# Final output rows: sample rows gathered into two PSUM banks and one buffer, with semaphore counts and stores renumbered to match

A Trainium2 kernel in raw Bass, reviewed for correctness before it was run.

## The reference

~~~python
import functools
import jax, jax.numpy as jnp
from jax import lax
import numpy as np
D_MODEL = 1024
BATCH = 1
SEQ = 1024
DEPTH = 2
DEC_BATCH = 8
DEC_SEQ = 8
PAST_LEN = 1024
PAGE_SIZE = 128
N_EVEN = (DEPTH + 1) // 2
N_ODD = DEPTH // 2
H_A = 8
HD_A = 64
W_A = H_A * HD_A
H_B = 8
BW_B = 64
W_B = H_B * BW_B
CONV_B = 4
C_LRU = 8.0
H_C = 8
CW_C = 128
W_C = H_C * CW_C
CHUNK = 128
D_FF = 3 * D_MODEL
CONV_F = 3
Q_BLOCK = 128
EPS = 1e-6
D_IN_EVEN = 3 * W_A + 2 * W_B
kernel_name = "stickbreak_rglru_chunkmlp_convffn_step"
def rmsnorm(x, g):
    xf = x.astype(jnp.float32)
    y = xf * lax.rsqrt(jnp.mean(xf * xf, axis=-1, keepdims=True) + EPS)
    return (y * g.astype(jnp.float32)).astype(x.dtype)
def causal_dwconv(x, buf, w, b):
    width = w.shape[0]
    t = x.shape[1]
    xp = jnp.concatenate([buf.astype(x.dtype), x], axis=1)
    y = b
    for j in range(width):
        y = y + w[j] * xp[:, j:j + t]
    return y, xp[:, xp.shape[1] - (width - 1):]
def sb_attend(q, k, v, bias, q_pos, k_pos):
    z = (jnp.einsum('bqhd,bkhd->bhqk', q, k).astype(jnp.float32) * (HD_A ** -0.5)
         + bias.astype(jnp.float32)[None, :, None, None])
    causal = k_pos[None, :] < q_pos[:, None]
    log_keep = jnp.where(causal, jax.nn.log_sigmoid(-z), 0.0)
    log_after = lax.cumsum(log_keep, axis=3, reverse=True) - log_keep
    w = jnp.where(causal, jnp.exp(jax.nn.log_sigmoid(z) + log_after), 0.0)
    return jnp.einsum('bhqk,bkhd->bqhd', w.astype(v.dtype), v)
def sb_prompt(q, k, v, bias):
    b, t, h, d = q.shape
    nb = t // Q_BLOCK
    qb = jnp.moveaxis(q.reshape(b, nb, Q_BLOCK, h, d), 1, 0)
    qpos = jnp.arange(t, dtype=jnp.int32).reshape(nb, Q_BLOCK)
    kpos = jnp.arange(t, dtype=jnp.int32)
    ob = lax.map(lambda a: sb_attend(a[0], k, v, bias, a[1], kpos), (qb, qpos))
    return jnp.moveaxis(ob, 0, 1).reshape(b, t, h, d)
def sb_cached(q, k, v, bias, k_past, v_past):
    past = k_past.shape[1]
    t = q.shape[1]
    k_all = jnp.concatenate([k_past.astype(k.dtype), k], axis=1)
    v_all = jnp.concatenate([v_past.astype(v.dtype), v], axis=1)
    q_pos = past + jnp.arange(t, dtype=jnp.int32)
    k_pos = jnp.arange(past + t, dtype=jnp.int32)
    return sb_attend(q, k_all, v_all, bias, q_pos, k_pos)
def _lin_combine(prev, nxt):
    a1, b1 = prev
    a2, b2 = nxt
    return a1 * a2, a2 * b1 + b2
def rglru(xc, h0, w_r, b_r, w_i, b_i, lam):
    b, t, _ = xc.shape
    xf = xc.astype(jnp.float32).reshape(b, t, H_B, BW_B)
    r = jax.nn.sigmoid(jnp.einsum('bthc,hcd->bthd', xf, w_r.astype(jnp.float32)) + b_r)
    i = jax.nn.sigmoid(jnp.einsum('bthc,hcd->bthd', xf, w_i.astype(jnp.float32)) + b_i)
    log_a = -C_LRU * r * jax.nn.softplus(-lam.astype(jnp.float32))
    a = jnp.exp(log_a).reshape(b, t, W_B)
    u = (jnp.sqrt(-jnp.expm1(2.0 * log_a)) * (i * xf)).reshape(b, t, W_B)
    u = u.at[:, 0].add(a[:, 0] * h0.astype(jnp.float32))
    _, h = lax.associative_scan(_lin_combine, (a, u), axis=1)
    return h.astype(xc.dtype), h[:, -1].astype(xc.dtype)
def even_mixer(xn, h0, conv_buf, attend, w_in, gq, gk, sb_bias, w_conv, b_conv, w_r, b_r, w_i, b_i, lam, w_out):
    b, t, _ = xn.shape
    proj = xn @ w_in
    q, k, v, xb, gb = jnp.split(proj, [W_A, 2 * W_A, 3 * W_A, 3 * W_A + W_B], axis=-1)
    q = rmsnorm(q.reshape(b, t, H_A, HD_A), gq)
    k = rmsnorm(k.reshape(b, t, H_A, HD_A), gk)
    v = v.reshape(b, t, H_A, HD_A)
    o_a = attend(q, k, v, sb_bias).reshape(b, t, W_A)
    xc, new_buf = causal_dwconv(xb, conv_buf, w_conv, b_conv)
    h, h_last = rglru(xc, h0, w_r, b_r, w_i, b_i, lam)
    o_b = h * jax.nn.gelu(gb)
    out = jnp.concatenate([o_a, o_b], axis=-1) @ w_out
    return out, k, v, h_last, new_buf
def chunk_mix(v, w_s, b_s):
    b, t, h, c = v.shape
    nc = -(-t // CHUNK)
    vp = jnp.pad(v, ((0, 0), (0, nc * CHUNK - t), (0, 0), (0, 0))).reshape(b, nc, CHUNK, h, c)
    w = w_s * jnp.tril(jnp.ones((CHUNK, CHUNK), w_s.dtype))
    o = jnp.einsum('hts,bnshc->bnthc', w, vp) + jnp.swapaxes(b_s, 0, 1)[:, :, None]
    return o.reshape(b, nc * CHUNK, h, c)[:, :t]
def odd_mixer(xn, w_in, gv, w_s, b_s, w_out):
    b, t, _ = xn.shape
    z = jax.nn.gelu(xn @ w_in)
    u, v = jnp.split(z, 2, axis=-1)
    v = rmsnorm(v.reshape(b, t, H_C, CW_C), gv.reshape(H_C, CW_C))
    vm = chunk_mix(v, w_s, b_s).reshape(b, t, W_C)
    return (u * vm) @ w_out, v.reshape(b, t, W_C)
def conv_ffn(xn, buf, w_g, w_u, w_c, b_c, w_d):
    g = xn @ w_g
    gc, new_buf = causal_dwconv(g, buf, w_c, b_c)
    return (jax.nn.gelu(gc) * (xn @ w_u)) @ w_d, new_buf
def setup_inputs(seed: int = 0) -> dict:
    key = jax.random.key(seed)
    ks = iter(jax.random.split(key, 48))
    f32 = jnp.float32
    def nrm(shape, scale):
        return jax.random.normal(next(ks), shape, f32) * scale
    n_pages = PAST_LEN // PAGE_SIZE
    n_used = DEC_BATCH * n_pages
    n_pool = (n_used * 5) // 4
    perm = jax.random.permutation(next(ks), n_pool)
    page_table = perm[:n_used].reshape(DEC_BATCH, n_pages).astype(jnp.int32)
    u = jax.random.uniform(next(ks), (N_EVEN, H_B, BW_B), f32, minval=0.9, maxval=0.999)
    sig = u ** (1.0 / C_LRU)
    lru_lambda = jnp.log(sig) - jnp.log1p(-sig)
    sb_bias = jax.random.uniform(next(ks), (N_EVEN, H_A), f32, minval=-8.0, maxval=-6.0)
    return {
        "x_prompt": nrm((BATCH, SEQ, D_MODEL), 1.0),
        "x_sample": nrm((DEC_BATCH, DEC_SEQ, D_MODEL), 1.0),
        "cache_k": nrm((N_EVEN, n_pool, PAGE_SIZE, H_A, HD_A), 1.0),
        "cache_v": nrm((N_EVEN, n_pool, PAGE_SIZE, H_A, HD_A), 1.0),
        "state_lru_h": nrm((N_EVEN, DEC_BATCH, W_B), 0.5),
        "state_lru_conv": nrm((N_EVEN, DEC_BATCH, CONV_B - 1, W_B), 1.0),
        "state_ffn_conv": nrm((DEPTH, DEC_BATCH, CONV_F - 1, D_FF), 1.0),
        "page_table": page_table,
        "g_mix": 1.0 + nrm((DEPTH, D_MODEL), 0.02),
        "g_ffn": 1.0 + nrm((DEPTH, D_MODEL), 0.02),
        "w_in_even": nrm((N_EVEN, D_MODEL, D_IN_EVEN), D_MODEL ** -0.5),
        "g_q": 1.0 + nrm((N_EVEN, HD_A), 0.02),
        "g_k": 1.0 + nrm((N_EVEN, HD_A), 0.02),
        "sb_bias": sb_bias,
        "w_conv_lru": nrm((N_EVEN, CONV_B, W_B), CONV_B ** -0.5),
        "b_conv_lru": nrm((N_EVEN, W_B), 0.02),
        "w_rgate": nrm((N_EVEN, H_B, BW_B, BW_B), BW_B ** -0.5),
        "b_rgate": nrm((N_EVEN, H_B, BW_B), 0.02),
        "w_igate": nrm((N_EVEN, H_B, BW_B, BW_B), BW_B ** -0.5),
        "b_igate": nrm((N_EVEN, H_B, BW_B), 0.02),
        "lru_lambda": lru_lambda,
        "w_out_even": nrm((N_EVEN, W_A + W_B, D_MODEL), (W_A + W_B) ** -0.5),
        "w_in_odd": nrm((N_ODD, D_MODEL, 2 * W_C), D_MODEL ** -0.5),
        "g_v": 1.0 + nrm((N_ODD, W_C), 0.02),
        "w_spatial": nrm((N_ODD, H_C, CHUNK, CHUNK), CHUNK ** -0.5),
        "b_spatial": 1.0 + nrm((N_ODD, H_C, CHUNK), 0.1),
        "w_out_odd": nrm((N_ODD, W_C, D_MODEL), W_C ** -0.5),
        "w_gate": nrm((DEPTH, D_MODEL, D_FF), D_MODEL ** -0.5),
        "w_up": nrm((DEPTH, D_MODEL, D_FF), D_MODEL ** -0.5),
        "w_ffn_conv": nrm((DEPTH, CONV_F, D_FF), CONV_F ** -0.5),
        "b_ffn_conv": nrm((DEPTH, D_FF), 0.02),
        "w_down": nrm((DEPTH, D_FF, D_MODEL), D_FF ** -0.5),
    }
def reference(x_prompt, x_sample, cache_k, cache_v, state_lru_h, state_lru_conv, state_ffn_conv, page_table,
              g_mix, g_ffn, w_in_even, g_q, g_k, sb_bias, w_conv_lru, b_conv_lru, w_rgate, b_rgate, w_igate, b_igate,
              lru_lambda, w_out_even, w_in_odd, g_v, w_spatial, b_spatial, w_out_odd,
              w_gate, w_up, w_ffn_conv, b_ffn_conv, w_down):
    bp, tp = x_prompt.shape[0], x_prompt.shape[1]
    bs = x_sample.shape[0]
    n_pages = page_table.shape[1]
    past = n_pages * PAGE_SIZE
    yp, ys = x_prompt, x_sample
    h0_p = jnp.zeros((bp, W_B), x_prompt.dtype)
    cbuf_p = jnp.zeros((bp, CONV_B - 1, W_B), x_prompt.dtype)
    fbuf_p = jnp.zeros((bp, CONV_F - 1, D_FF), x_prompt.dtype)
    last_chunk_start = ((tp - 1) // CHUNK) * CHUNK
    kp_l, vp_l, ks_l, vs_l, hp_l, hs_l, cp_l, cs_l = [], [], [], [], [], [], [], []
    chp_l, chs_l, fp_l, fs_l = [], [], [], []
    for l in range(DEPTH):
        if l % 2 == 0:
            e = l // 2
            ev = (w_in_even[e], g_q[e], g_k[e], sb_bias[e], w_conv_lru[e], b_conv_lru[e], w_rgate[e], b_rgate[e],
                  w_igate[e], b_igate[e], lru_lambda[e], w_out_even[e])
            k_past = cache_k[e][page_table].reshape(bs, past, H_A, HD_A)
            v_past = cache_v[e][page_table].reshape(bs, past, H_A, HD_A)
            attend_s = functools.partial(sb_cached, k_past=k_past, v_past=v_past)
            m_p, k_p, v_p, h_p, c_p = even_mixer(rmsnorm(yp, g_mix[l]), h0_p, cbuf_p, sb_prompt, *ev)
            m_s, k_s, v_s, h_s, c_s = even_mixer(rmsnorm(ys, g_mix[l]), state_lru_h[e], state_lru_conv[e],
                                                 attend_s, *ev)
            kp_l.append(k_p); vp_l.append(v_p); ks_l.append(k_s); vs_l.append(v_s)
            hp_l.append(h_p); hs_l.append(h_s); cp_l.append(c_p); cs_l.append(c_s)
        else:
            o = l // 2
            od = (w_in_odd[o], g_v[o], w_spatial[o], b_spatial[o], w_out_odd[o])
            m_p, vr_p = odd_mixer(rmsnorm(yp, g_mix[l]), *od)
            m_s, vr_s = odd_mixer(rmsnorm(ys, g_mix[l]), *od)
            chp_l.append(vr_p[:, last_chunk_start:]); chs_l.append(vr_s)
        yp = yp + m_p
        ys = ys + m_s
        fw = (w_gate[l], w_up[l], w_ffn_conv[l], b_ffn_conv[l], w_down[l])
        f_p, fb_p = conv_ffn(rmsnorm(yp, g_ffn[l]), fbuf_p, *fw)
        f_s, fb_s = conv_ffn(rmsnorm(ys, g_ffn[l]), state_ffn_conv[l], *fw)
        yp = yp + f_p
        ys = ys + f_s
        fp_l.append(fb_p); fs_l.append(fb_s)
    return (yp, ys,
            jnp.stack(kp_l), jnp.stack(vp_l), jnp.stack(ks_l), jnp.stack(vs_l),
            jnp.stack(hp_l), jnp.stack(hs_l), jnp.stack(cp_l), jnp.stack(cs_l),
            jnp.stack(chp_l), jnp.stack(chs_l), jnp.stack(fp_l), jnp.stack(fs_l))
_drawn_inputs = setup_inputs
def setup_inputs(seed=0):
    import zlib
    import numpy as np
    out = dict(_drawn_inputs(seed))
    spreads = {}
    factors = {'g_q': 8.0,
     'g_k': 2.924,
     'sb_bias': 3.824,
     'b_rgate': 8.0,
     'b_igate': 7.991,
     'g_v': 2.86,
     'b_ffn_conv': 3.828}
    for name, (base, spread) in spreads.items():
        noise = np.random.default_rng([zlib.crc32(name.encode()), seed]).standard_normal(out[name].shape)
        drawn = base * np.exp(spread * noise) if base else spread * noise
        out[name] = __import__('jax').numpy.asarray(drawn.astype(out[name].dtype))
    for name, factor in factors.items():
        out[name] = (out[name] * factor).astype(out[name].dtype)
    return out
~~~

## The kernel before

This version failed with a data race:

~~~text
PsumBankConflict: PSUM bank conflict (core 0): DVE READ(psum_all) and the earlier PE WRITE(psum_all) both use PSUM bank 2, partitions 0-31, and nothing orders them: the earlier instruction is PE instruction #15851 and engine DVE is only synchronized with PE instructions through #15850. Two engines may not access one 2048-byte PSUM bank within the same 32-partition quadrant at the same time, reads included and whether or not their bytes overlap (here partitions 0-63 on PE and 0-127 on DVE): the bank is one single-ported RAM per partition and the hardware does not arbitrate. On trn2 the NEFF runs to completion and NRT reports TRAINIUM_NC_ERROR_TYPE_PSUM_COLLISION (NRT_EXEC_COMPLETED_WITH_ERR, code 1004), a colliding read can return corrupted data and a colliding Activation or DVE write is mostly dropped; measured for every pairing of a PE write, an Activation read or write and a DVE read or write in one block, clean across quadrants and across banks. Order the two with a semaphore wait, or put them on different banks. (neuron-cc's scheduler fences such pairs, in a pass concourse does not run; Tile serializes the accesses to each PSUM bank.)
Prior Instruction I-13935 :  PE Matmult out=[dt.float32@psum_all_set+1408:[[4096, 64], [1, 128]]] in=[dt.float32@identity_set:[[128, 128], [1, 128]], dt.float32@x_residual_set+1024:[[8736, 128], [1, 64]]] start_tensor_calc=True stop_tensor_calc=True is_transpose=True tile_size=(128, 64) tile_position=(0, 0)  update:S[turned_rows]++1
[cut]
~~~

Parts that the change does not touch are left out, as marked.

~~~python
from contextlib import ExitStack
import concourse.bass as bass
from concourse import mybir
F32 = mybir.dt.float32
F32R = mybir.dt.float32r
ACT = mybir.ActivationFunctionType
ALU = mybir.AluOpType
P = 128
D = 1024
KT = D // P
SEQ = 1024
NSEQ, SLEN = 8, 8
NS = NSEQ * SLEN
CH = 364
T = 3 * CH
PAGE, PAGES = 128, 8
HD = 64
FF = 3 * D
FT = FF // P
EPS = 1e-6
MASKED = -1.0e30
class Order:
    def __init__(self, eng, sem):
        self.eng, self.sem, self.base, self.k = eng, sem, 0, 0
        self.last = None
# ... lines 26 to 32 left out
    def after(self):
        self.eng.wait_ge(*self.last)
    def enter(self, i, per):
        self.start, self.per = self.base + self.k, per
# ... lines 37 to 40 left out
class Weights:
    def __init__(self, nc, ctx):
        self.raw = ctx.enter_context(nc.sbuf_tensor("w_raw", [P, 2, D], F32))
        self.hi = ctx.enter_context(nc.sbuf_tensor("w_hi_part", [P, 2, D], F32R))
        self.lo = ctx.enter_context(nc.sbuf_tensor("w_lo_part", [P, 2, D], F32R))
        self.in0 = ctx.enter_context(nc.semaphore("slab_in_even"))
        self.in1 = ctx.enter_context(nc.semaphore("slab_in_odd"))
        self.skew = 0
        self.s_hi = ctx.enter_context(nc.semaphore("slab_hi_ready"))
        self.s_lo = ctx.enter_context(nc.semaphore("slab_lo_ready"))
        self.used = ctx.enter_context(nc.semaphore("slab_used"))
    def load(self, sp, n, par, src):
# ... lines 53 to 56 left out
        sp.dma_start(dst, src).then_inc(self.in1 if par else self.in0, 16)
    def split_hi(self, act, n, half, par, free=None, dst=None):
        act.wait_ge(self.in1 if par else self.in0, 16 * (half + 1))
        act.wait_ge(*(free if free else (self.used, n + 1 - self.skew)))
        act.activation(dst if dst is not None else self.hi[:, par, :], self.raw[:, par, :],
                       ACT.Copy).then_inc(self.s_hi, 1)
    def split_hi_at(self, act, n, half, raw, dst, free):
        act.wait_ge(self.in1 if raw else self.in0, 16 * (half + 1))
        act.wait_ge(*free)
        act.activation(dst, self.raw[:, raw, :], ACT.Copy).then_inc(self.s_hi, 1)
# ... lines 67 to 69 left out
    def split_lo(self, pool, n, par, hi=None, dst=None):
        pool.wait_ge(self.s_hi, n + 1)
        pool.tensor_tensor(dst if dst is not None else self.lo[:, par, :], self.raw[:, par, :],
                           (hi if hi is not None else self.hi[:, par, :]).bitcast(F32),
                           ALU.subtract).then_inc(self.s_lo, 1)
    def wait_job(self, eng, n):
        eng.wait_ge(self.used, n + 3 - self.skew)
    def wait_ready(self, pe, n):
        pe.wait_ge(self.s_lo, n + 3)
# ... lines 79 to 91 left out
class Core:
    def __init__(self, nc, ctx, dram):
        self.nc, self.dram = nc, dram
        def sb(name, shape, dt=F32):
            return ctx.enter_context(nc.sbuf_tensor(name, shape, dt))
# ... lines 97 to 102 left out
        self.ps = ctx.enter_context(nc.psum_tensor("psum_all", [P, 8, 512], F32))
# ... lines 104 to 106 left out
    def even_constants(self, ctx):
        def sb(name, shape):
            return ctx.enter_context(self.nc.sbuf_tensor(name, shape, F32))
# ... lines 110 to 115 left out
    def sem(self, name):
        self.phase_sems.append(self.nc.alloc_semaphore(name + self.phase))
# ... lines 118 to 128 left out
def phase_load(core):
    core.phase = "_load"
    nc, dr, w = core.nc, core.dram, core.w
    with ExitStack() as ctx:
        xs = ctx.enter_context(nc.sbuf_tensor("x_rows", [P, 9, D], F32))
        prow = ctx.enter_context(nc.sbuf_tensor("param_rows", [74, P], F32))
        crow = ctx.enter_context(nc.sbuf_tensor("conv_state_rows", [24, 512], F32))
        hrow = ctx.enter_context(nc.sbuf_tensor("h_state_rows", [8, 512], F32))
        sm = ctx.enter_context(nc.sbuf_tensor("softplus_steps", [P, 8, 4], F32))
# ... lines 138 to 148 left out
        def _(sp):
# ... lines 150 to 162 left out
            for at, name in ((72, "g_q"), (73, "g_k")):
                for half in range(2):
                    sp.dma_start(prow[at:at + 1, half * HD:(half + 1) * HD], dr[name]).then_inc(small_in, 16)
            sp.dma_start(crow[:, :], dr["state_lru_conv"].rearrange("e s j c -> (e s j) c")).then_inc(small_in, 16)
            sp.dma_start(hrow[:, :], dr["state_lru_h"][0]).then_inc(small_in, 16)
# ... lines 168 to 173 left out
        def _(pool):
            pool.sem_inc(w.s_lo, 2)
            pool.memset(core.ident[:, :], 0.0).then_inc(const_ready, 1)
            pool.memset(core.ones[:, :], 1.0).then_inc(const_ready, 1)
            pool.memset(core.blk[:, :], 0.0).then_inc(const_ready, 1)
# ... lines 179 to 194 left out
        def _(pe):
            pe.sem_inc(w.used, 2)
            pe.wait_ge(const_ready, 4)
            for n, (t, g) in enumerate(groups):
# ... lines 199 to 201 left out
                if n >= 6:
                    pe.wait_ge(act_copied if n % 2 == 0 else dve_copied, (n - 6) // 2 + 1)
                for q in range(4):
                    k = 4 * g + q
# ... lines 206 to 215 left out
            mm.then_inc(small_tr, 1)
        def copy_group(eng, copy, n, sem_done):
            t, g = groups[n]
            rows = P if t < 8 else NS
            eng.wait_ge(tr_done, n + 1)
            copy(core.x[:, 4 * g:4 * g + 4, t * P:t * P + rows],
                 core.ps[:, n % 6, :].rearrange("p (q c) -> p q c", q=4)[:, :, 0:rows]).then_inc(sem_done, 1)
# ... lines 223 to 272 left out
class Norm:
    def __init__(self, core, ctx, tag, act_hi, act_lo, sums, squares, gain):
        self.core, self.hi, self.lo, self.sums, self.sq, self.gain = core, act_hi, act_lo, sums, squares, gain
        def sem(name):
# ... lines 277 to 317 left out
CUT = ((0, 384), (384, 768), (768, T))
SLABS = "xqkvg"
GROUP = len(SLABS)
SIDE = (
# ... lines 322 to 334 left out
LANES = 3
# ... lines 336 to 386 left out
class BankTable:
    def __init__(self, units):
        self.bank, self.before, self.at, self.emptied, self.edges = {}, {}, {}, {}, []
        last, count = {}, dict(lane=0, ring=0, tail=0, dve=0, act=0, filled=0, closed=0)
# ... lines 391 to 441 left out
def phase_even(core, mix, k_sample, spill):
# ... lines 443 to 446 left out
    NU, PER = len(units), len(SIDE)
    KEYS, NEW = PAGES * PAGE, PAGES * PAGE + SLEN
    with ExitStack() as ctx:
        def sb(name, shape, dt=F32):
            return ctx.enter_context(nc.sbuf_tensor(name, shape, dt))
# ... lines 452 to 485 left out
        with ExitStack() as proj:
            act_hi = proj.enter_context(nc.sbuf_tensor("in_hi_even", [P, KT, T], F32R))
            act_lo = proj.enter_context(nc.sbuf_tensor("in_lo_even", [P, KT, T], F32R))
# ... lines 489 to 522 left out
        def lane(key):
            a, b = CUT[key[1]]
            return bank(key, 0, b - a)
        def wait_filled(eng, key):
            eng.wait_ge(filled, banks.at[key])
        def wait_emptied(eng, key):
            for who, count in banks.emptied[key]:
                eng.wait_ge(emptied_by[who], count)
        def tiles_of(c):
            return ((3 * c, P), (3 * c + 1, P), (3 * c + 2, P if c < 2 else T - SEQ))
        def page_loader(eng, cache):
            pages = cache.rearrange("n t h d -> n t (h d)")
            def load(s, pg, dst, arrived):
                number = eng.value_load(table[:, bass.ds(s * PAGES + pg, 1)].bitcast(mybir.dt.int32)[0:1, 0:1],
                                        min_val=0, max_val=pages.shape[0] - 1)
                eng.dma_start(dst, pages[bass.ds(number, 1)].rearrange("o t c -> (o t) c")).then_inc(arrived, 16)
            return load
        @block.sync
        def _(sp):
# ... lines 542 to 604 left out
            sp.wait_ge(st_ready, 1)
            sp.dma_start(dr["lru_h_prompt"][0], st[0:1, :]).then_inc(stored, 16)
            sp.dma_start(dr["lru_h_sample"][0], st[1:9, :]).then_inc(stored, 16)
            sp.dma_start(dr["lru_conv_prompt"][0, 0], st[9:12, :]).then_inc(stored, 16)
            sp.dma_start(dr["lru_conv_sample"][0].rearrange("s j c -> (s j) c"), st[12:36, :]).then_inc(stored, 16)
            sp.wait_ge(stored, 64)
            sp.wait_ge(v_out, 128)
            sp.wait_ge(k_out0, 16 * 8)
# ... lines 613 to 848 left out
        def _(act):
# ... lines 850 to 868 left out
            def transposed(u):
                n = units[u][3]
                wait_filled(act, ("T", u, 0))
                if u:
                    act.wait_ge(pv_done, u)
                act.copy(wtr[:, 0, 0:n], bank(("T", u, 0), 0, n)).then_inc(read_act, 1)
            def split(which, group):
                n = slab_number(which, group)
                before = n - 2
                w.split_hi(act, n, n // 2, n % 2, (filled, banks.at[SLABS[before % GROUP], 2, before // GROUP]))
            def rows(key):
# ... lines 880 to 891 left out
                if c < 2:
                    act.copy(dst, src).then_inc(read_act, 1)
                else:
                    act.copy(dst[:, 0:2, :], src[:, 0:2, :]).then_inc(read_act, 1)
                    act.copy(dst[0:NS, 2, :], src[0:NS, 2, :]).then_inc(read_act, 1)
            def cached_keys(s, part):
                wait_filled(act, ("K", s, part))
                if s:
                    act.wait_ge(qk_done, s)
                else:
                    act.wait_ge(mixed, 4)
                act.copy(ktr[:, part // 2, 0:512], bank(("K", s, part), 0, 512)).then_inc(read_act, 1)
            def cached_sigmoids(u):
                z = core.ps[:, 3:5, :]
# ... lines 906 to 921 left out
            def cached_weights(u, part):
# ... lines 923 to 926 left out
                if part == 2:
                    act.copy(wtn, bank(key, 0, P, SLEN)).then_inc(read_act, 1)
                else:
                    act.copy(wtr_s[:, 4 * part:4 * part + 4, :].rearrange("p g r -> p (g r)"), bank(key, 0, 512)
                             ).then_inc(read_act, 1)
            def side(key):
# ... lines 933 to 972 left out
                elif kind == "P":
                    act.wait_ge(pk_tr, 1)
                    act.wait_ge(k_out0, 16 * 8)
                    act.wait_ge(k_out1, 16 * 8)
                    act.copy(st, bank(key, 0, 512, 36)).then_inc(st_ready, 1)
                elif kind == "N":
                    act.wait_ge(new_done, 1)
                    act.copy(zn[:, :, :].rearrange("p u t -> p (u t)"), core.ps[:, 7, 0:32]).then_inc(new_read, 1)
                elif kind == "K" and group % 2 == 0:
                    cached_keys(which, group)
# ... lines 983 to 1262 left out
class Lead:
    def __init__(self, core, tag, hi, lo, sq, gain, ready):
        self.core, self.hi, self.lo, self.sq, self.gain, self.ready = core, hi, lo, sq, gain, ready
        def sem(name):
# ... lines 1267 to 1306 left out
class FfnParams:
    def __init__(self, core, layer, scratch, par, state, rows_free):
        self.core, self.layer, self.par, self.state, self.rows_free = core, layer, par, state, rows_free
        self.rows, self.prow = scratch[0:96, 0:512], scratch[0:96, 512:640]
# ... lines 1311 to 1323 left out
    def turn(self, pe):
        ps, ident = self.core.ps, self.core.ident
        pe.wait_ge(self.small_in, 16 * 8)
        for q in range(4):
            pe.transpose(ps[:, 6, 96 * q:96 * q + 96], self.rows[:, q * P:(q + 1) * P], ident[0:96, 0:96])
        pe.transpose(ps[:, 7, 0:96], self.prow, ident[0:96, 0:96]).then_inc(self.small_tr, 1)
    def copy(self, act):
        ps = self.core.ps
        act.wait_ge(self.small_tr, 1)
        act.copy(self.state[:, :, :].rearrange("p (g q) c -> p q g c", q=4),
                 ps[:, 6, 0:384].rearrange("p (q g c) -> p q g c", q=4, g=6)).then_inc(self.copied, 1)
        act.copy(self.par[:, :], ps[:, 7, 0:96]).then_inc(self.copied, 1)
class Output:
    def __init__(self, core, tag, src, hi, lo, weight, next_slabs, gain, lead_hi, lead_lo, sq, params):
        self.core, self.tag, self.src, self.hi, self.lo = core, tag, src, hi, lo
        self.weight, self.next_slabs, self.params = weight, next_slabs, params
# ... lines 1340 to 1375 left out
    def split_act(self, act, k):
        act.activation(self.hi[:, k, :], self.src[:, k, :], ACT.Copy).then_inc(self.hi_ready, 1)
    def split_low(self, eng, k):
        eng.wait_ge(self.hi_ready, k + 1)
        eng.tensor_tensor(self.lo[:, k, :], self.src[:, k, :], self.hi[:, k, :].bitcast(F32), ALU.subtract
                          ).then_inc(self.lo_ready, 1)
# ... lines 1382 to 1394 left out
class Ffn:
    TURNS = FT // 2
    def __init__(self, core, layer, hi, lo, buf, before, params, next_slabs):
        self.core, self.layer, self.hi, self.lo, self.buf, self.before = core, layer, hi, lo, buf, before
        self.params, self.next_slabs = params, next_slabs
# ... lines 1400 to 1413 left out
    def down_bank(self, m, last):
        return (self.core.bank_a, self.core.bank_b)[(m + 1 - last) % 2]
    def turns(self, eng, body, order=None, per=0):
        with eng.Fori(0, self.TURNS - 1) as i:
            if order:
# ... lines 1419 to 1423 left out
    def sync(self, sp):
# ... lines 1425 to 1445 left out
        for q in range(4):
            sp.dma_start(out_p[q], rows[18 * q:18 * q + 2, :, :]).then_inc(self.stored, 16)
            sp.dma_start(out_s[q], rows[18 * q + 2:18 * q + 18, :, :]).then_inc(self.stored, 16)
    def gpsimd(self, pool):
        w, n0, b = self.core.w, self.n0, self.buf
# ... lines 1451 to 1537 left out
    def scalar(self, act):
        w, n0, b = self.core.w, self.n0, self.buf
        j0 = n0 - self.skew
        self.before.lead.roots_act(act)
        def split(n, half, slot, raw, j):
            w.split_hi_at(act, n, half, raw, w.hi[:, slot, :], (w.used, j + 1))
        def split_down(n, half, raw, k, free):
            w.split_hi_at(act, n, half, raw, b.d_hi[:, k, :], free)
        def gelu(f):
# ... lines 1547 to 1554 left out
        def body(i, last):
# ... lines 1556 to 1559 left out
            if last:
# ... lines 1561 to 1566 left out
                return
            split(n + 4, half + 2, 0, 0, j + 4)
            gelu(2 * i + 1)
            split_down(n + 5, half + 2, 1, 0, used_up)
            split_down(n + 6, half + 3, 0, 1, used_up)
            hidden_hi(i, 1)
            split(n + 7, half + 3, 1, 1, j + 5)
            gelu(2 * i + 2)
            split(n + 8, half + 4, 0, 0, j + 6)
        self.turns(act, body)
    def state_rows_act(self, act):
        act.wait_ge(self.rows_tr, 1)
        for a, n in ((0, 4), (4, 2)):
            act.copy(self.buf.rows[:, a:a + n, :], self.core.ps[0:72, 6 + a // 4, 0:n * P]
                     .rearrange("p (g c) -> p g c", c=P)).then_inc(self.rows_copied, 1)
    def vector(self, dve, behind_residual):
# ... lines 1583 to 1591 left out
        def gate(i, r, q, between=None):
# ... lines 1593 to 1603 left out
            o.did(dve.tensor_copy(xs[:, :, 2:2 + SLEN],
                                  gb[:, 2 + SEQ:2 + SEQ + NS].rearrange("p (s t) -> p s t", t=SLEN)))
            for j in (1, 0):
                if between:
                    between(1 - j)
                o.after()
                o.did(dve.scalar_tensor_tensor(gc[:, :], gb[:, j:j + T], tap(j), gc[:, :], ALU.mult, ALU.add))
            gcs = gc[:, SEQ:SEQ + NS].rearrange("p (s t) -> p s t", t=SLEN)
            o.after()
            o.did(dve.tensor_scalar(gcs, xs[:, :, 2:2 + SLEN], tap(2), tap(3), ALU.mult, ALU.add))
            o.did(dve.tensor_copy(b.pk[:, bass.ds(f, 1), 0:2], gb[:, SEQ:SEQ + 2]))
            o.did(dve.tensor_copy(b.pk[:, bass.ds(f, 1), 2:18].rearrange("p o (s j) -> p (o s) j", j=2),
                                  xs[:, :, SLEN:2 + SLEN]))
            o.after()
            o.did(dve.scalar_tensor_tensor(gcs, xs[:, :, 1:1 + SLEN], tap(1), gcs, ALU.mult, ALU.add))
            o.after()
            dve.scalar_tensor_tensor(gcs, xs[:, :, 0:SLEN], tap(0), gcs, ALU.mult, ALU.add
                                     ).then_inc(self.gc_ready, 1)
        def up(i, k):
            job_done(i, 1 + 2 * k)
            dve.wait_ge(self.gr_ready, 2 * i + k + 1)
            dve.tensor_tensor(chunks(b.hb[:, :]), core.bank_b[:, :, 0:CH], chunks(b.conv[:, :]), ALU.mult
                              ).then_inc(self.evac, 1)
            dve.wait_ge(self.hh_ready, 2 * i + k + 1)
            dve.tensor_tensor(b.h_lo[:, k, :], b.hb[:, :], b.h_hi[:, k, :].bitcast(F32), ALU.subtract
                              ).then_inc(self.hl_ready, 1)
        gate(0, 0, 0)
        def body(i, last):
            q = 12 * i
            dve.wait_ge(self.gc_ready, 2 * i + 1)
            up(i, 0)
            gate(i, 1, q + 2)
            up(i, 1)
            def residual(m):
                dve.wait_ge(self.down_done, 8 * i + 9 + m)
                tile = chunks(core.x[:, m, :])
                dve.tensor_tensor(tile, tile, self.down_bank(m, last)[:, :, 0:CH], ALU.add).then_inc(self.evac, 1)
            if not last:
                gate(i, 2, q + 4, residual)
                for m in range(2, KT):
                    residual(m)
                return
            for m in range(KT):
                residual(m)
                behind_residual(m)
        self.turns(dve, body, o, 18)
class Rows:
    def __init__(self, core, ffn, ys):
        self.core, self.ffn, self.ys = core, ffn, ys
        self.turned, self.act_copied, self.dve_copied, self.stored = (core.sem(n + "_rows") for n in (
            "turned", "act_copied", "dve_copied", "stored"))
    def tensor(self, pe, m):
        pe.wait_ge(*self.ffn.residual_done(m))
        if m:
            pe.wait_ge(self.act_copied, 2 * m)
            pe.wait_ge(self.dve_copied, m)
        else:
            pe.wait_ge(self.ffn.rows_copied, 2)
        ps, x, ident = self.core.ps, self.core.x, self.core.ident
        for t in range(8):
            mm = pe.transpose(ps[:, 6 + t // 4, (t % 4) * P:(t % 4 + 1) * P], x[:, m, t * P:(t + 1) * P], ident[:, :])
            if t % 4 == 3:
                mm.then_inc(self.turned, 1)
        pe.transpose(ps[0:NS, 2, 384:512], x[:, m, SEQ:SEQ + NS], ident[:, :]).then_inc(self.turned, 1)
    def scalar(self, act):
        for m in range(KT):
            self.buffer_free(act, m)
            y = self.ys[m % 3]
            act.wait_ge(self.turned, 3 * m + 1)
            act.copy(y[:, 0:4, :], self.core.ps[:, 6, :].rearrange("p (t c) -> p t c", c=P)
                     ).then_inc(self.act_copied, 1)
            act.wait_ge(self.turned, 3 * m + 3)
            act.copy(y[0:NS, 8, :], self.core.ps[0:NS, 2, 384:512]).then_inc(self.act_copied, 1)
    def vector(self, dve, m):
        self.buffer_free(dve, m)
        dve.wait_ge(self.turned, 3 * m + 2)
        dve.tensor_copy(self.ys[m % 3][:, 4:8, :], self.core.ps[:, 7, :].rearrange("p (t c) -> p t c", c=P)
                        ).then_inc(self.dve_copied, 1)
    def buffer_free(self, eng, m):
        if m >= 3:
            eng.wait_ge(self.stored, 48 * (m - 2))
    def sync(self, sp):
        yp = self.core.dram["y_prompt"][0].rearrange("(t p) n -> p t n", p=P)
        ysm = self.core.dram["y_sample"].rearrange("s t n -> (s t) n")
        for m in range(KT):
            c = slice(m * P, (m + 1) * P)
            y = self.ys[m % 3]
            sp.wait_ge(self.act_copied, 2 * m + 1)
            sp.dma_start(yp[:, 0:4, c], y[:, 0:4, :]).then_inc(self.stored, 16)
            sp.wait_ge(self.dve_copied, m + 1)
            sp.dma_start(yp[:, 4:8, c], y[:, 4:8, :]).then_inc(self.stored, 16)
            sp.wait_ge(self.act_copied, 2 * m + 2)
            sp.dma_start(ysm[:, c], y[0:NS, 8, :]).then_inc(self.stored, 16)
        sp.wait_ge(self.stored, 48 * KT)
class Odd:
    def __init__(self, core, hi, lo, buf, ffn, lead):
        self.core, self.hi, self.lo, self.buf, self.ffn, self.lead = core, hi, lo, buf, ffn, lead
        self.n0 = core.slabs
        core.slabs += 16
        core.w.skew += 16
        (self.w_in, self.b_zero, self.prep_tr, self.prep_copied, self.masked, self.lane_filled, self.lane_read,
         self.v_gelu, self.u_gelu, self.v_tr, self.squared, self.summed, self.logged, self.scaled, self.tok_ready,
         self.tok_out, self.mix_done, self.sample_done, self.added, self.mixed, self.padded) = (
             core.sem(n + "_odd") for n in (
                 "spatial_in", "b_zero", "prep_tr", "prep_copied", "masked", "lane_filled", "lane_read", "v_gelu",
                 "u_gelu", "v_tr", "squared", "summed", "logged", "scaled", "tok_ready", "tok_out", "mix_done",
                 "sample_done", "added", "mixed", "padded"))
    @staticmethod
    def at(h, is_u, c):
        return 6 * h + 3 * is_u + c
    @staticmethod
    def lane_bank(f):
        return f if f < 6 else f % 3
    def sync(self, sp, next_slabs):
        w, dr, b, n0 = self.core.w, self.core.dram, self.buf, self.n0
        w_odd, w_s = dr["w_in_odd"][0], dr["w_spatial"][0]
        sp.dma_start(b.bs[:, :, :].rearrange("p h t -> p (h t)"), dr["b_spatial"].rearrange("o h t -> o (h t)")
                     .to_broadcast((P, 8 * P))).then_inc(self.w_in, 16)
        sp.dma_start(b.gv[:, :, :].rearrange("p h t -> p (h t)"), dr["g_v"].to_broadcast((P, 8 * P))
                     ).then_inc(self.w_in, 16)
        sp.wait_ge(*self.ffn.all_split())
        sp.dma_start(b.wraw, w_s.rearrange("h t s -> t h s")).then_inc(self.w_in, 16)
        sp.wait_ge(self.b_zero, 1)
        for s in range(NSEQ):
            sp.dma_start(b.braw[8 * s:8 * s + 8, :, 8 * s:8 * s + 8],
                         w_s[:, 0:SLEN, 0:SLEN].rearrange("h t s -> t h s")).then_inc(self.w_in, 16)
        for h in range(8):
            if h < 7:
                w.load(sp, n0 + 2 * h + 2, 0, square_slab(w_odd, (h + KT + 1) * P))
                w.load(sp, n0 + 2 * h + 3, 1, square_slab(w_odd, (h + 1) * P))
            else:
                for par in range(2):
                    w.load(sp, n0 + 16 + par, par, next_slabs[par])
            sp.wait_ge(self.tok_ready, 9 * h + 9)
            c = slice(h * P, (h + 1) * P)
            sp.dma_start(dr["chunk_v_prompt"][0, 0, :, c], b.vtok[:, 7, :]).then_inc(self.tok_out, 16)
            sp.dma_start(dr["chunk_v_sample"][0].rearrange("s t c -> (s t) c")[:, c], b.vtok[0:NS, 8, :]
                         ).then_inc(self.tok_out, 16)
    def zero(self, pool):
        pool.wait_ge(*self.ffn.all_split())
        pool.memset(self.buf.braw, 0.0).then_inc(self.b_zero, 1)
    def gpsimd(self, pool, out):
# ... lines 1746 to 1773 left out
    def first(self, pe):
        w = self.core.w
        w.wait_ready(pe, self.n0)
        pe.wait_ge(*self.ffn.residual_done(KT - 2))
        for k in range(KT):
            if k == 4:
# ... lines 1780 to 1788 left out
    def prepare(self, pe):
        b, ident = self.buf, self.core.ident
        pe.wait_ge(self.w_in, 16 * 11)
        pe.wait_ge(self.ffn.rows_copied, 2)
        pe.wait_ge(*self.ffn.residual_done(KT - 1))
        for h in range(8):
            pe.transpose(self.core.ps[:, 6 + h // 4, (h % 4) * P:(h % 4 + 1) * P], b.wraw[:, h, :], ident[:, :])
# ... lines 1796 to 1835 left out
    def scalar(self, act, out):
# ... lines 1837 to 1845 left out
        def squares(h):
# ... lines 1847 to 1850 left out
            else:
                act.wait_ge(self.ffn.stored, 16 * 8)
            for i, (t, n) in enumerate(((0, 4), (4, 4), (8, 1))):
                m = P if i < 2 else NS
# ... lines 1855 to 1863 left out
        for i in range(2):
            act.copy(b.wt[:, 4 * i:4 * i + 4, :], ps[:, 6 + i, :].rearrange("p (h t) -> p h t", h=4)
                     ).then_inc(self.prep_copied, 1)
        act.copy(b.wb[:, :, :], ps[0:NS, 5, :].rearrange("p (h t) -> p h t", h=8)).then_inc(self.prep_copied, 1)
        self.lead.roots_act(act)
        gelu_v(0)
# ... lines 1870 to 1894 left out
    def vector(self, dve, out):
# ... lines 1896 to 1920 left out
        def combine(h):
            dve.wait_ge(self.u_gelu, h + 1)
            for i in range(3):
# ... lines 1924 to 1929 left out
                else:
                    dst = b.uv[:, h, SEQ:SEQ + NS].rearrange("p (n t) -> p n t", t=SLEN)
                    u = b.ub[h % 2][:, SEQ:SEQ + NS].rearrange("p (n t) -> p n t", t=SLEN)
                    src = ps[:, 7, 256:256 + NS].rearrange("p (n t) -> p n t", t=SLEN)
                    bias = b.bs[:, h, 0:SLEN].unsqueeze(1).to_broadcast((P, NSEQ, SLEN))
# ... lines 1935 to 1938 left out
        self.lead.scale_dve(dve)
        dve.wait_ge(self.ffn.stored, 16 * 8)
        dve.memset(b.vtok[:, 8, :], 1.0).then_inc(self.padded, 1)
        dve.memset(b.uv[:, :, SEQ + NS:T], 0.0).then_inc(self.padded, 1)
        dve.wait_ge(self.prep_tr, 1)
        evacuate(0, 0)
# ... lines 1945 to 1967 left out
def phase_rest(core, mix, spill):
    core.phase = ""
    nc, dr = core.nc, core.dram
    w_odd, w_odd_out = dr["w_in_odd"][0], dr["w_out_odd"][0]
    def tensors(stack, names, shape, dt=F32):
        return [stack.enter_context(nc.sbuf_tensor(n, shape, dt)) for n in names]
    def ffn_buffers(stack, tag):
        b = Buffers()
        b.h_hi, b.h_lo = tensors(stack, ["hidden_hi" + tag, "hidden_lo" + tag], [P, 2, T], F32R)
        b.d_hi, b.d_lo = tensors(stack, ["w_down_hi" + tag, "w_down_lo" + tag], [P, 2, D], F32R)
        (b.xs,) = tensors(stack, ["gate_sample" + tag], [P, NSEQ, 2 + SLEN])
        return b
    def gate_rows(stack, tag):
        (gb,) = tensors(stack, ["gate_padded" + tag], [P, T + 4])
        gc, hb = tensors(stack, ["gate_conv" + tag, "hidden" + tag], [P, T])
        return gb, gc, hb
    def state_rows(stack, tag):
        (pk,) = tensors(stack, ["new_state_columns" + tag], [P, FT, 18])
        (rows,) = tensors(stack, ["new_state_rows" + tag], [72, 6, P])
        return pk, rows
    f1 = Buffers()
    with ExitStack() as ctx:
        a_hi, a_lo = tensors(ctx, ["operand_hi_a", "operand_lo_a"], [P, KT, T], F32R)
        (scratch,) = tensors(ctx, ["square_scratch"], [P, T])
        (par,) = tensors(ctx, ["ffn_params"], [P, 96])
        (state,) = tensors(ctx, ["ffn_state_columns"], [P, FT, 16])
        with ExitStack() as s:
            c_hi, c_lo = tensors(s, ["operand_hi_c", "operand_lo_c"], [P, KT, T], F32R)
        with ExitStack() as s:
            with ExitStack() as s2:
                f0 = ffn_buffers(s2, "_ffn0")
            ob = Buffers()
            (ob.uv,) = tensors(s, ["mixed_odd"], [P, KT, T])
            f0.gb, f0.conv, f0.hb = gate_rows(s, "_ffn0")
            with ExitStack() as s2:
                f0.pk, f0.rows = state_rows(s2, "_ffn0")
            (ob.vtok,) = tensors(s, ["v_tokens"], [P, 9, P])
            tensors(s, ["behind_v_tokens"], [P, 48])
            ob.wt, ob.bs, ob.gv = tensors(s, ["mix_weights", "mix_bias", "v_gain_rows"], [P, 8, P])
            (ob.wb,) = tensors(s, ["mix_weights_sample"], [NS, 8, NS])
            (ob.ss,) = tensors(s, ["v_token_scale"], [P, 9])
            ob.vb, ob.ub = f0.gb, [f0.conv[:, :], f0.hb[:, :]]
            ob.wraw = f0.conv[:, 0:1024].rearrange("p (h s) -> p h s", h=8)
            ob.braw = f0.hb[0:NS, 0:512].rearrange("p (h s) -> p h s", h=8)
    with ExitStack() as ctx:
        f1 = ffn_buffers(ctx, "_ffn1")
        f1.gb, f1.conv, f1.hb = gate_rows(ctx, "_ffn1")
        f1.pk, f1.rows = state_rows(ctx, "_ffn1")
        ys = tensors(ctx, ["y_rows0", "y_rows1", "y_rows2"], [P, 9, P])
    params0 = FfnParams(core, 0, scratch, par, state, None)
    out0 = Output(core, "_out_even", mix, c_hi, c_lo, dr["w_out_even"][0],
                  (square_slab(dr["w_gate"][0], 0), square_slab(dr["w_up"][0], 0)),
                  lambda m: core.g_ffn(0, m), a_hi, a_lo, scratch, params0)
    ffn0 = Ffn(core, 0, a_hi, a_lo, f0, out0, params0, (square_slab(w_odd, D), square_slab(w_odd, 0)))
    odd_lead = Lead(core, "_odd_lead", a_hi, a_lo, scratch, lambda m: core.g_mix(1, m), ffn0.residual_done)
    odd = Odd(core, a_hi, a_lo, ob, ffn0, odd_lead)
    params1 = FfnParams(core, 1, scratch, par, state, (odd_lead.s_sum, KT - 1))
    out1 = Output(core, "_out_odd", ob.uv, a_hi, a_lo, w_odd_out,
                  (square_slab(dr["w_gate"][1], 0), square_slab(dr["w_up"][1], 0)),
                  lambda m: core.g_ffn(1, m), c_hi, c_lo, scratch, params1)
    ffn1 = Ffn(core, 1, c_hi, c_lo, f1, out1, params1, ())
    rows = Rows(core, ffn1, ys)
    x_back = core.sem("x_back")
    with ExitStack() as ctx:
        block = ctx.enter_context(nc.Block())
        @block.sync
        def _(sp):
            params0.load(sp)
            even_output_load(sp, core, spill, x_back)
            out0.slabs(sp)
            ffn0.sync(sp)
            odd.sync(sp, (square_slab(w_odd_out, 0), square_slab(w_odd_out, P)))
            params1.load(sp)
            out1.slabs(sp)
            ffn1.sync(sp)
            rows.sync(sp)
            for done, count in ((ffn0.stored, 128), (odd.tok_out, 256), (ffn1.stored, 128)):
                sp.wait_ge(done, count)
        @block.gpsimd
        def _(pool):
            out0.gpsimd(pool)
            ffn0.gpsimd(pool)
            odd.zero(pool)
            for m in range(KT):
                odd_lead.add_squares(pool, m)
            odd.gpsimd(pool, out1)
            out1.gpsimd(pool)
            ffn1.gpsimd(pool)
        @block.tensor
        def _(pe):
            out0.tensor(pe)
            ffn0.tensor(pe)
            odd.tensor(pe)
            def mix_before(k):
                if k == 3:
                    odd.mix(pe, 7)
            out1.tensor(pe, ((odd.lane_read, 48), (odd.mixed, 24)), mix_before)
            def rows_behind(m):
                if m == 2:
                    rows.tensor(pe, 0)
                rows.tensor(pe, m - 1)
            ffn1.tensor(pe, rows_behind)
            rows.tensor(pe, KT - 1)
        @block.scalar
        def _(act):
            for k in range(KT):
                out0.split_act(act, k)
            out0.scalar(act)
            ffn0.scalar(act)
            ffn0.state_rows_act(act)
            for m in range(KT):
                odd_lead.tile_act(act, m)
            odd.scalar(act, out1)
            out1.scalar(act)
            ffn1.scalar(act)
            ffn1.state_rows_act(act)
            rows.scalar(act)
        @block.vector
        def _(dve):
            for k in range(KT):
                out0.split_low(dve, k)
            dve.wait_ge(x_back, 16 * KT)
            out0.vector(dve)
            def lead_behind(m):
                if m:
                    odd_lead.tile_dve(dve, m - 1)
                if m == KT - 1:
                    odd_lead.tile_dve(dve, m)
            ffn0.vector(dve, lead_behind)
            odd.vector(dve, out1)
            out1.vector(dve)
            def rows_behind(m):
                if m:
                    rows.vector(dve, m - 1)
                if m == KT - 1:
                    rows.vector(dve, m)
            ffn1.vector(dve, rows_behind)
def build(nc, dram):
    with ExitStack() as ctx:
        core = Core(nc, ctx, dram)
        spill = nc.dram_tensor("x_spill", (P, KT, T), F32, kind="Internal").ap()
        with ExitStack() as even:
            mix = even.enter_context(nc.sbuf_tensor("mixed_even", [P, KT, T], F32))
            core.even_constants(even)
            phase_load(core)
            k_sample = even.enter_context(nc.sbuf_tensor("k_sample_columns", [P, 4, NS], F32))
# ... lines 2114 to 2116 left out
OUTS = [("y_prompt", (1, SEQ, D)), ("y_sample", (NSEQ, SLEN, D)),
        ("k_prompt", (1, 1, SEQ, 8, HD)), ("v_prompt", (1, 1, SEQ, 8, HD)),
        ("k_sample", (1, NSEQ, SLEN, 8, HD)), ("v_sample", (1, NSEQ, SLEN, 8, HD)),
        ("lru_h_prompt", (1, 1, 512)), ("lru_h_sample", (1, NSEQ, 512)),
# ... lines 2121 to 2123 left out
_INS = ["x_prompt", "x_sample", "cache_k", "cache_v", "state_lru_h", "state_lru_conv", "state_ffn_conv", "page_table",
# ... lines 2125 to 2127 left out
def kernel(**inputs):
# ... lines 2129 to 2132 left out
    nc = _bacc.Bacc("TRN2", target_bir_lowering=False, num_devices=1)
    arrays, dram = {}, {}
    for name in _INS:
        a = _np.ascontiguousarray(inputs[name])
# ... lines 2137 to 2139 left out
        dram[name] = nc.dram_tensor(f"in_{name}_dram", a.shape, _mybir.dt.from_np(a.dtype), kind="ExternalInput").ap()
    for i, (name, shape) in enumerate(OUTS):
        dram[name] = nc.dram_tensor(f"out_{i}_dram", shape, _mybir.dt.float32, kind="ExternalOutput").ap()
    build(nc, dram)
    r = _run(nc, [arrays], core_ids=[0])
    return tuple(r.results[0][f"out_{i}_dram"] for i in range(len(OUTS)))
~~~

## The change

The last phase transposes the residual `x` back to token rows while the final FFN's residual additions are still running. This version takes the 64 sample tokens out of the per-tile path. Their eight transposes now go in two groups of four into PSUM banks 0 and 1, once the down projection has finished with those banks. ScalarE copies each group into a dedicated `y_sample_rows` buffer, and a single contiguous DMA stores it. The prompt path keeps three rotating row buffers and drops to two transposed banks and two stores per tile.

~~~diff
--- before.py
+++ after.py
@@ -1647,55 +1647,63 @@
                 residual(m)
                 behind_residual(m)
         self.turns(dve, body, o, 18)
 class Rows:
-    def __init__(self, core, ffn, ys):
-        self.core, self.ffn, self.ys = core, ffn, ys
-        self.turned, self.act_copied, self.dve_copied, self.stored = (core.sem(n + "_rows") for n in (
-            "turned", "act_copied", "dve_copied", "stored"))
+    def __init__(self, core, ffn, ys, ysample):
+        self.core, self.ffn, self.ys, self.ysample = core, ffn, ys, ysample
+        self.turned, self.act_copied, self.dve_copied, self.stored, self.s_turned, self.s_copied, self.s_stored = (
+            core.sem(n + "_rows") for n in ("turned", "act_copied", "dve_copied", "stored", "s_turned", "s_copied",
+                                            "s_stored"))
     def tensor(self, pe, m):
         pe.wait_ge(*self.ffn.residual_done(m))
         if m:
-            pe.wait_ge(self.act_copied, 2 * m)
+            pe.wait_ge(self.act_copied, m)
             pe.wait_ge(self.dve_copied, m)
         else:
             pe.wait_ge(self.ffn.rows_copied, 2)
-        ps, x, ident = self.core.ps, self.core.x, self.core.ident
         for t in range(8):
-            mm = pe.transpose(ps[:, 6 + t // 4, (t % 4) * P:(t % 4 + 1) * P], x[:, m, t * P:(t + 1) * P], ident[:, :])
+            mm = pe.transpose(self.core.ps[:, 6 + t // 4, (t % 4) * P:(t % 4 + 1) * P],
+                              self.core.x[:, m, t * P:(t + 1) * P], self.core.ident[:, :])
             if t % 4 == 3:
                 mm.then_inc(self.turned, 1)
-        pe.transpose(ps[0:NS, 2, 384:512], x[:, m, SEQ:SEQ + NS], ident[:, :]).then_inc(self.turned, 1)
+    def sample(self, pe, half):
+        for q in range(4):
+            mm = pe.transpose(self.core.ps[0:NS, half, q * P:(q + 1) * P], self.core.x[:, 4 * half + q, SEQ:SEQ + NS],
+                              self.core.ident[:, :])
+        mm.then_inc(self.s_turned, 1)
     def scalar(self, act):
         for m in range(KT):
             self.buffer_free(act, m)
-            y = self.ys[m % 3]
-            act.wait_ge(self.turned, 3 * m + 1)
-            act.copy(y[:, 0:4, :], self.core.ps[:, 6, :].rearrange("p (t c) -> p t c", c=P)
+            act.wait_ge(self.turned, 2 * m + 1)
+            act.copy(self.ys[m % 3][:, 0:4, :], self.core.ps[:, 6, :].rearrange("p (t c) -> p t c", c=P)
                      ).then_inc(self.act_copied, 1)
-            act.wait_ge(self.turned, 3 * m + 3)
-            act.copy(y[0:NS, 8, :], self.core.ps[0:NS, 2, 384:512]).then_inc(self.act_copied, 1)
+            if m >= KT - 2:
+                half = m - (KT - 2)
+                act.wait_ge(self.s_turned, half + 1)
+                act.copy(self.ysample[:, half * 512:(half + 1) * 512], self.core.ps[0:NS, half, :]
+                         ).then_inc(self.s_copied, 1)
     def vector(self, dve, m):
         self.buffer_free(dve, m)
-        dve.wait_ge(self.turned, 3 * m + 2)
+        dve.wait_ge(self.turned, 2 * m + 2)
         dve.tensor_copy(self.ys[m % 3][:, 4:8, :], self.core.ps[:, 7, :].rearrange("p (t c) -> p t c", c=P)
                         ).then_inc(self.dve_copied, 1)
     def buffer_free(self, eng, m):
         if m >= 3:
-            eng.wait_ge(self.stored, 48 * (m - 2))
+            eng.wait_ge(self.stored, 32 * (m - 2))
     def sync(self, sp):
         yp = self.core.dram["y_prompt"][0].rearrange("(t p) n -> p t n", p=P)
-        ysm = self.core.dram["y_sample"].rearrange("s t n -> (s t) n")
         for m in range(KT):
             c = slice(m * P, (m + 1) * P)
             y = self.ys[m % 3]
-            sp.wait_ge(self.act_copied, 2 * m + 1)
+            sp.wait_ge(self.act_copied, m + 1)
             sp.dma_start(yp[:, 0:4, c], y[:, 0:4, :]).then_inc(self.stored, 16)
             sp.wait_ge(self.dve_copied, m + 1)
             sp.dma_start(yp[:, 4:8, c], y[:, 4:8, :]).then_inc(self.stored, 16)
-            sp.wait_ge(self.act_copied, 2 * m + 2)
-            sp.dma_start(ysm[:, c], y[0:NS, 8, :]).then_inc(self.stored, 16)
-        sp.wait_ge(self.stored, 48 * KT)
+        sp.wait_ge(self.s_copied, 2)
+        sp.dma_start(self.core.dram["y_sample"].rearrange("s t n -> (s t) n"), self.ysample[:, :]
+                     ).then_inc(self.s_stored, 16)
+        sp.wait_ge(self.stored, 32 * KT)
+        sp.wait_ge(self.s_stored, 16)
 class Odd:
     def __init__(self, core, hi, lo, buf, ffn, lead):
         self.core, self.hi, self.lo, self.buf, self.ffn, self.lead = core, hi, lo, buf, ffn, lead
         self.n0 = core.slabs
@@ -2012,9 +2020,10 @@
     with ExitStack() as ctx:
         f1 = ffn_buffers(ctx, "_ffn1")
         f1.gb, f1.conv, f1.hb = gate_rows(ctx, "_ffn1")
         f1.pk, f1.rows = state_rows(ctx, "_ffn1")
-        ys = tensors(ctx, ["y_rows0", "y_rows1", "y_rows2"], [P, 9, P])
+        ys = tensors(ctx, ["y_rows0", "y_rows1", "y_rows2"], [P, 8, P])
+        (ysample,) = tensors(ctx, ["y_sample_rows"], [NS, D])
     params0 = FfnParams(core, 0, scratch, par, state, None)
     out0 = Output(core, "_out_even", mix, c_hi, c_lo, dr["w_out_even"][0],
                   (square_slab(dr["w_gate"][0], 0), square_slab(dr["w_up"][0], 0)),
                   lambda m: core.g_ffn(0, m), a_hi, a_lo, scratch, params0)
@@ -2025,9 +2034,9 @@
     out1 = Output(core, "_out_odd", ob.uv, a_hi, a_lo, w_odd_out,
                   (square_slab(dr["w_gate"][1], 0), square_slab(dr["w_up"][1], 0)),
                   lambda m: core.g_ffn(1, m), c_hi, c_lo, scratch, params1)
     ffn1 = Ffn(core, 1, c_hi, c_lo, f1, out1, params1, ())
-    rows = Rows(core, ffn1, ys)
+    rows = Rows(core, ffn1, ys, ysample)
     x_back = core.sem("x_back")
     with ExitStack() as ctx:
         block = ctx.enter_context(nc.Block())
         @block.sync
@@ -2066,9 +2075,11 @@
                 if m == 2:
                     rows.tensor(pe, 0)
                 rows.tensor(pe, m - 1)
             ffn1.tensor(pe, rows_behind)
+            rows.sample(pe, 0)
             rows.tensor(pe, KT - 1)
+            rows.sample(pe, 1)
         @block.scalar
         def _(act):
             for k in range(KT):
                 out0.split_act(act, k)
~~~

## The check

The check is the build for the chip, then a run in the instruction-level simulator with its race detector on. The run must end, and the outputs must be finite and agree with the reference within bounds. The ways it can end:

A. it passes
B. a data race: two accesses to the same memory (SBUF, PSUM or DRAM) that nothing orders, a PSUM bank conflict among them
C. a semaphore race: a wait that different increments can meet, or an increment or clear that is not ordered with a wait and can change what the wait sees
D. deadlock or hang: instructions wait on each other for ever, whether the build finds the cycle, the simulator stops, or the run times out
E. NaN or inf turns up in an output or on the way
F. wrong values: finite, but they differ from the reference by more than the check allows
G. a read of memory that was never written or still holds another tile's data, or an access out of bounds
H. the build refuses the kernel: no space, an operand or instruction that the hardware rules do not allow, or a check of the builder such as low-precision accumulation
I. the chip stops the program with an error

## The review, before the run

**PSUM banks 0 and 1 (the reported conflict).** In the last turn `down_bank(m, last)` picks `(m + 1 - 1) % 2`, so even tiles use `bank_a` and odd tiles `bank_b`. The old report, a DVE read of bank 2 just after `rows.vector(0)`, fits residual 2 and places `bank_a` on banks 0-2. `rows_behind` can only sensibly run for m = 2..7, so its last call is `rows.tensor(pe, 6)`, which waits for `residual_done(6)`. `rows.sample(pe, 0)` follows on the same engine, after the last DVE read of `bank_a`. Residual 7 reads banks 3-5. `sample(1)` follows `rows.tensor(pe, 7)`. ACT reads bank 0 after `s_turned` 1 and bank 1 after `s_turned` 2, and PE never rewrites either. Safe.

**Banks 6 and 7.** PE waits for `act_copied >= m` and `dve_copied >= m`. ACT and DVE each add one per tile. `turned` now rises by two per tile, and the waits are 2m+1 and 2m+2. Tile 0 still waits for `rows_copied` 2. Safe.

**x tiles.** `sample(0)` reads tiles 0..3 after residual 6, and `sample(1)` reads tiles 4..7 after residual 7. Safe.

**Progress.** DVE's `rows.vector(m-1)` needs PE's `rows.tensor(m-1)`, which needs residual m-1 and the copies of tile m-2. All of these come earlier. ACT increments `act_copied` for tile 6 before it waits on `s_turned`, and `sample(0)` waits on nothing from ACT. No cycle found.

**SBUF.** The f1 group overlays `operand_hi_a` and `operand_lo_a`, 2 × 34,944 = 69,888 bytes per partition. The FFN buffers take 52,096, the three `ys` take 12,288 and `ysample` takes 4,096. The total is 68,480 plus small padding, so the group stays clear of `scratch`, `par` and `state`. The operands' last readers are finished well before this.

**Layout.** Each transpose takes [128, 64] to [64, 128] at columns `q * P` of bank `half`, copied to `half * 512`. The feature index is `(4 * half + q) * 128 + c`, as before. Every byte of `ysample` is written before its store, and `s_copied` 2 covers both halves. All data is fp32 and these transposes do not accumulate.

**Row buffers and `stored` (least trusted).** Each tile issues two DMAs, all adding 16 to the one semaphore `stored`. Reuse is gated by `eng.wait_ge(self.stored, 32 * (m - 2))`. At m = 3 ACT and DVE wait for 32, meaning both stores of tile 0.

SP issues tile 1's stores after `act_copied >= 2` and `dve_copied >= 2`, and tile 2's similarly. SP never waits on `stored` inside the loop. Up to six DMAs can be in flight, worth 96. The value 32 can be reached by tile 1's pair, or by a mix, while tile 0's store still reads `ys[0]`. ACT would then overwrite `y[:, 0:4]`, and DVE `y[:, 4:8]`.

The Trainium skill's page "DMA: Bandwidth & Descriptors" says DMAs from one issuing engine do not complete in FIFO order. It asks for one semaphore per in-flight slot. Other parts of the kernel appear to follow that: `slab_in_even`/`slab_in_odd`, `k_out0`/`k_out1`, and full-count waits such as `x_back, 16 * KT`. This change only renumbers 48 to 32, and three buffers still share one counter.

The earlier run stopped at tile 0's sample transpose, before any `buffer_free` wait could be judged. The open question is whether the detector treats stores on one SP queue as ordered. The split semaphores elsewhere suggest it does not.

**Other counts.** The final waits `32 * KT` and `s_stored` 16 are full counts. Three extra semaphores are unlikely to exhaust the 256 on the core, of which some are reserved.

Chances: A 29%, B 10%, C 52%, D 3%, E 0.5%, F 2%, G 1%, H 2%, I 0.5%.

Forecast: C

## The result

The version failed with a semaphore race.

~~~text
SemaphoreRace: Activation (I-14701) waits for semaphore $184 stored_rows >= 32, which can be met by SP (I-9058) (incremented it to 16), SP (I-9060) (incremented it to 32) and also by SP (I-9062) (incremented it to 48), SP (I-9064) (incremented it to 64): on hardware the wait may pass after either.
~~~

## The repair

A later version passed the same check. Against the failing version:

~~~diff
--- before.py
+++ after.py
@@ -1644,21 +1644,21 @@
                     residual(m)
                 return
             for m in range(KT):
                 residual(m)
                 behind_residual(m)
         self.turns(dve, body, o, 18)
 class Rows:
     def __init__(self, core, ffn, ys, ysample):
         self.core, self.ffn, self.ys, self.ysample = core, ffn, ys, ysample
-        self.turned, self.act_copied, self.dve_copied, self.stored, self.s_turned, self.s_copied, self.s_stored = (
-            core.sem(n + "_rows") for n in ("turned", "act_copied", "dve_copied", "stored", "s_turned", "s_copied",
-                                            "s_stored"))
+        self.turned, self.act_copied, self.dve_copied, self.s_turned, self.s_copied, self.s_stored = (
+            core.sem(n + "_rows") for n in ("turned", "act_copied", "dve_copied", "s_turned", "s_copied", "s_stored"))
+        self.stored = [core.sem(f"stored{k}_rows") for k in range(3)]
     def tensor(self, pe, m):
         pe.wait_ge(*self.ffn.residual_done(m))
         if m:
             pe.wait_ge(self.act_copied, m)
             pe.wait_ge(self.dve_copied, m)
         else:
             pe.wait_ge(self.ffn.rows_copied, 2)
         for t in range(8):
             mm = pe.transpose(self.core.ps[:, 6 + t // 4, (t % 4) * P:(t % 4 + 1) * P],
@@ -1682,32 +1682,33 @@
                 act.copy(self.ysample[:, half * 512:(half + 1) * 512], self.core.ps[0:NS, half, :]
                          ).then_inc(self.s_copied, 1)
     def vector(self, dve, m):
         self.buffer_free(dve, m)
         dve.wait_ge(self.turned, 2 * m + 2)
         dve.tensor_copy(self.ys[m % 3][:, 4:8, :], self.core.ps[:, 7, :].rearrange("p (t c) -> p t c", c=P)
                         ).then_inc(self.dve_copied, 1)
     def buffer_free(self, eng, m):
         if m >= 3:
-            eng.wait_ge(self.stored, 32 * (m - 2))
+            eng.wait_ge(self.stored[m % 3], 32 * (m // 3))
     def sync(self, sp):
         yp = self.core.dram["y_prompt"][0].rearrange("(t p) n -> p t n", p=P)
         for m in range(KT):
             c = slice(m * P, (m + 1) * P)
             y = self.ys[m % 3]
             sp.wait_ge(self.act_copied, m + 1)
-            sp.dma_start(yp[:, 0:4, c], y[:, 0:4, :]).then_inc(self.stored, 16)
+            sp.dma_start(yp[:, 0:4, c], y[:, 0:4, :]).then_inc(self.stored[m % 3], 16)
             sp.wait_ge(self.dve_copied, m + 1)
-            sp.dma_start(yp[:, 4:8, c], y[:, 4:8, :]).then_inc(self.stored, 16)
+            sp.dma_start(yp[:, 4:8, c], y[:, 4:8, :]).then_inc(self.stored[m % 3], 16)
         sp.wait_ge(self.s_copied, 2)
         sp.dma_start(self.core.dram["y_sample"].rearrange("s t n -> (s t) n"), self.ysample[:, :]
                      ).then_inc(self.s_stored, 16)
-        sp.wait_ge(self.stored, 32 * KT)
+        for k in range(3):
+            sp.wait_ge(self.stored[k], 32 * len(range(k, KT, 3)))
         sp.wait_ge(self.s_stored, 16)
 class Odd:
     def __init__(self, core, hi, lo, buf, ffn, lead):
         self.core, self.hi, self.lo, self.buf, self.ffn, self.lead = core, hi, lo, buf, ffn, lead
         self.n0 = core.slabs
         core.slabs += 16
         core.w.skew += 16
         (self.w_in, self.b_zero, self.prep_tr, self.prep_copied, self.masked, self.lane_filled, self.lane_read,
          self.v_gelu, self.u_gelu, self.v_tr, self.squared, self.summed, self.logged, self.scaled, self.tok_ready,
~~~

## Why

The fault is in the reuse gate of the three prompt row buffers. Both stores of every tile add to one semaphore, through `.then_inc(self.stored, 16)` on the store of `y[:, 0:4, :]` and again on the store of `y[:, 4:8, :]`. The gate is `eng.wait_ge(self.stored, 32 * (m - 2))`.

The threshold in the tool's message is 32. `32 * (m - 2)` equals 32 only at m = 3, so the reported wait is ScalarE's `buffer_free` for tile 3, which reuses `ys[0]`. It is meant to say that both stores of tile 0 have finished.

SP issues two stores per tile in loop order, and nothing else increments `stored`. The four increments in the message, counted up to 16, 32, 48 and 64, are therefore tile 0's two stores followed by tile 1's two.

Nothing holds tile 1's stores back until tile 0's have finished. SP waits only for `act_copied` and `dve_copied` at `m + 1`. Its first wait on `stored` is `sp.wait_ge(self.stored, 32 * KT)`, after the loop. ScalarE has already copied tiles 0 to 2 when it reaches the gate, so tile 1's stores can be in flight beside tile 0's. A value of 32 does not say whose increments it is made of, and that is what the tool reports. VectorE calls the same `buffer_free` and had the same fault; the tool stopped at ScalarE's wait first.

The repair gives each buffer its own semaphore, `self.stored = [core.sem(f"stored{k}_rows") for k in range(3)]`. The stores increment `self.stored[m % 3]`, and the gate becomes `eng.wait_ge(self.stored[m % 3], 32 * (m // 3))`.

At m = 3 the gate waits for 32 on semaphore 0. Only tile 0's pair can have added to it, because tile 3's first store needs `act_copied` 4, and ScalarE reaches that only after passing this same gate. That also covers VectorE, whose wait for 32 cannot be met by a store of tile 3. Tiles 4 and 5 wait for 32 on semaphores 1 and 2. Tiles 6 and 7 wait for 64, made of tiles 0 and 3, and of tiles 1 and 4. At ScalarE's gates each threshold is the full count of what has been issued on that semaphore, and a store beyond it that VectorE's gate may meet was issued only after ScalarE passed the same gate, so the order of completion no longer matters. This cures the fault rather than silencing the check.

The final loop over `32 * len(range(k, KT, 3))` waits for 96, 96 and 64. It follows from the split; the old final wait of 256 was a full count and was not at fault. The sample path (banks 0 and 1, `ysample`, `s_turned`, `s_copied`, `s_stored`) is not altered by the repair and has no part in this fault.

The gate is older than this change, which only renumbered `48 * (m - 2)` to `32 * (m - 2)`. The earlier run stopped at a bank conflict involving tile 0's sample transpose, before it could report the gate.

The evidence does not show whether a mistimed wait would have occurred in practice, nor why the tool lists tile 1's stores and not tile 2's.

## On a chip

It could do harm. The Trainium skill's page "DMA: Bandwidth & Descriptors" says completion is not FIFO per issuing engine, and that a wait on a semaphore shared by two DMAs in flight was seen on trn2 to pass early; here ScalarE or VectorE could overwrite `ys[0]` while a slow DMA engine still reads tile 0, and wrong rows could reach `y_prompt`. This rests on that page and the code; no chip run is shown, and whether tile 0's store would still be in flight that late is not settled.

## The review in hindsight

The review forecast C and named the cause. The deciding step was to put m = 3 into the gate, get 32, and then ask what else could supply 32: "SP never waits on `stored` inside the loop." That turned a change that looked like plain renumbering into a shared counter with several stores in flight. The message names the same wait value, and its four stores are among the six the review counted as possibly in flight.

Its one open question, whether the detector treats stores on one SP queue as ordered, is answered by the run for this wait: it does not take the four stores' increments of `stored` as ordered.

One detail is looser than it should be. The review says 32 can be reached "by tile 1's pair, or by a mix". The DMA page says each engine's increment lands only after that engine's earlier writes, and these 128-partition stores should use all 16 engines. Tile 1's whole pair would then not count ahead of tile 0's. The mix is the real hazard: eight engines that have finished all four stores add 32 while the other eight have added nothing.

## What to carry to other kernels

When a ring of buffers is emptied by DMAs, list every DMA that may be in flight when a reuse wait is reached, and check that the threshold is the full count of all that may have been issued on that semaphore before the wait passes, apart from those issued only once the counted ones have finished. If it is less, hold the other DMAs back until the counted ones have finished, or give each buffer its own semaphore, even when one engine issues all the stores, and make the same check on each of them for every engine that waits. The Trainium skill's page "DMA: Bandwidth & Descriptors" asks for one semaphore per in-flight slot. When a change renumbers semaphore counts, check again that the wait itself is sound, because an earlier failure may have stopped the run before that wait was judged.
